# Kernel start reordered: token transposes, input loads and the squares behind the first norm; weight-sum steps of chunk 5 shifted

A Trainium2 kernel in raw Bass, reviewed for correctness before it was run.

## The reference

~~~python
import math
import jax, jax.numpy as jnp
from jax import lax
import numpy as np
D_MODEL = 1024
BATCH = 1
SEQ = 256
DEPTH = 1
DEC_BATCH = 8
DEC_SEQ = 1
PAST_LEN = 2048
PAGE_SIZE = 128
CONV_DIM = D_MODEL
CONV_W = 3
HEAD_DIM = 64
N_HEADS = D_MODEL // HEAD_DIM
N_KV = max(N_HEADS // 8, 1)
GROUP = N_HEADS // N_KV
WINDOW = 128
ATTN_BLOCK = 128
ATTN_SCALE = HEAD_DIM ** -0.5
N_BUCKETS = 32
MAX_DISTANCE = 128
NEG_INF = -1e30
N_EXPERTS = 32
TOP_K = 4
D_EXPERT = D_MODEL
SWIGLU_ALPHA = 1.702
SWIGLU_LIMIT = 7.0
MOE_BLOCK = 128
EPS = 1e-5
IN_SPLITS = (CONV_DIM, CONV_DIM, CONV_DIM, N_HEADS * HEAD_DIM, N_KV * HEAD_DIM, N_KV * HEAD_DIM, D_MODEL, D_MODEL)
IN_DIM = sum(IN_SPLITS)
kernel_name = 'hybrid_shortconv_swa_moe_step'
def rmsnorm(x, w):
    xf = x.astype(jnp.float32)
    y = xf * lax.rsqrt(jnp.mean(xf * xf, axis=-1, keepdims=True) + EPS) * w.astype(jnp.float32)
    return y.astype(x.dtype)
def t5_bucket(rel):
    n = jnp.maximum(rel, 0)
    max_exact = N_BUCKETS // 2
    nf = jnp.maximum(n, 1).astype(jnp.float32)
    large = max_exact + (jnp.log(nf / max_exact) / math.log(MAX_DISTANCE / max_exact) * (N_BUCKETS - max_exact)).astype(jnp.int32)
    large = jnp.minimum(large, N_BUCKETS - 1)
    return jnp.where(n < max_exact, n, large)
def causal_short_conv(u, prefix, w):
    T = u.shape[1]
    full = jnp.concatenate([prefix.astype(u.dtype), u], axis=1)
    out = full[:, 0:T] * w[0]
    for j in range(1, CONV_W):
        out = out + full[:, j:j + T] * w[j]
    return out, full[:, -(CONV_W - 1):]
def attn_core(qb, kk, vv, rel, valid, rel_bias, sinks):
    Q, S = rel.shape
    s = jnp.einsum('bnqkgd,bnskd->bnkgqs', qb, kk).astype(jnp.float32) * ATTN_SCALE
    bias = rel_bias[t5_bucket(rel)].astype(jnp.float32)
    s = s + bias.transpose(2, 0, 1).reshape(N_KV, GROUP, Q, S)
    s = jnp.where(valid[None, :, None, None], s, NEG_INF)
    sink = jnp.broadcast_to(sinks.astype(jnp.float32).reshape(N_KV, GROUP, 1, 1), s.shape[:-1] + (1,))
    p = jax.nn.softmax(jnp.concatenate([s, sink], axis=-1), axis=-1)[..., :-1]
    return jnp.einsum('bnkgqs,bnskd->bnqkgd', p.astype(vv.dtype), vv)
def window_attention_prompt(q, k, v, rel_bias, sinks):
    b, T = q.shape[:2]
    nb = T // ATTN_BLOCK
    qb = q.reshape(b, nb, ATTN_BLOCK, N_KV, GROUP, HEAD_DIM)
    kb = k.reshape(b, nb, ATTN_BLOCK, N_KV, HEAD_DIM)
    vb = v.reshape(b, nb, ATTN_BLOCK, N_KV, HEAD_DIM)
    pad = ((0, 0), (1, 0), (0, 0), (0, 0), (0, 0))
    kk = jnp.concatenate([jnp.pad(kb, pad)[:, :-1], kb], axis=2)
    vv = jnp.concatenate([jnp.pad(vb, pad)[:, :-1], vb], axis=2)
    rel = jnp.arange(ATTN_BLOCK)[:, None] + ATTN_BLOCK - jnp.arange(2 * ATTN_BLOCK)[None, :]
    k_pos = (jnp.arange(nb) * ATTN_BLOCK)[:, None] - ATTN_BLOCK + jnp.arange(2 * ATTN_BLOCK)[None, :]
    valid = ((rel >= 0) & (rel < WINDOW))[None] & (k_pos >= 0)[:, None, :]
    out = attn_core(qb, kk, vv, rel, valid, rel_bias, sinks)
    w = min(WINDOW, T)
    return out.reshape(b, T, N_HEADS * HEAD_DIM), k[:, -w:], v[:, -w:]
def window_attention_sample(q, k, v, k_past, v_past, rel_bias, sinks):
    b, T = q.shape[:2]
    W = k_past.shape[1]
    kk = jnp.concatenate([k_past.astype(k.dtype), k], axis=1)
    vv = jnp.concatenate([v_past.astype(v.dtype), v], axis=1)
    rel = jnp.arange(T)[:, None] + W - jnp.arange(W + T)[None, :]
    valid = ((rel >= 0) & (rel < WINDOW))[None]
    out = attn_core(q.reshape(b, 1, T, N_KV, GROUP, HEAD_DIM), kk[:, None], vv[:, None], rel, valid, rel_bias, sinks)
    return out.reshape(b, T, N_HEADS * HEAD_DIM), kk[:, -W:], vv[:, -W:]
def moe_ffn(h, w_router, b_router, w_up, b_up, w_down, b_down):
    T, D = h.shape
    logits = jnp.einsum('td,de->te', h, w_router).astype(jnp.float32) + b_router.astype(jnp.float32)
    top_vals, top_idx = lax.top_k(logits, TOP_K)
    gates = jax.nn.softmax(top_vals, axis=-1)
    TK = T * TOP_K
    n_blocks = -(-TK // MOE_BLOCK) + N_EXPERTS
    n_rows = n_blocks * MOE_BLOCK
    flat_e = top_idx.reshape(TK)
    flat_tok = jnp.repeat(jnp.arange(T, dtype=jnp.int32), TOP_K)
    flat_g = gates.reshape(TK)
    order = jnp.argsort(flat_e)
    sorted_e = flat_e[order]
    counts = jnp.bincount(flat_e, length=N_EXPERTS)
    padded = (counts + MOE_BLOCK - 1) // MOE_BLOCK * MOE_BLOCK
    pad_end = jnp.cumsum(padded)
    pad_start = pad_end - padded
    start = jnp.cumsum(counts) - counts
    dest = pad_start[sorted_e] + jnp.arange(TK) - start[sorted_e]
    row_tok = jnp.full((n_rows,), T, jnp.int32).at[dest].set(flat_tok[order])
    row_gate = jnp.zeros((n_rows,), jnp.float32).at[dest].set(flat_g[order])
    block_expert = jnp.minimum(jnp.searchsorted(pad_end, jnp.arange(n_blocks) * MOE_BLOCK, side='right'), N_EXPERTS - 1)
    xs = jnp.concatenate([h, jnp.zeros((1, D), h.dtype)], axis=0)[row_tok].reshape(n_blocks, MOE_BLOCK, D)
    def expert_block(args):
        xb, e = args
        u = xb @ w_up[e] + b_up[e]
        glu = jnp.minimum(u[:, 0::2], SWIGLU_LIMIT)
        lin = jnp.clip(u[:, 1::2], -SWIGLU_LIMIT, SWIGLU_LIMIT)
        a = glu * jax.nn.sigmoid(SWIGLU_ALPHA * glu) * (lin + 1)
        return a @ w_down[e] + b_down[e]
    ys = lax.map(expert_block, (xs, block_expert))
    y = jax.ops.segment_sum(ys.reshape(n_rows, D).astype(jnp.float32) * row_gate[:, None], row_tok, num_segments=T + 1)[:T]
    return y.astype(h.dtype)
def trunk_layer(x, conv_prefix, k_past, v_past, rel_bias, attn_norm_w, w_in, conv_w, q_norm_w, k_norm_w, sinks,
                w_out, ffn_norm_w, w_router, b_router, w_up, b_up, w_down, b_down):
    b, T, _ = x.shape
    h = rmsnorm(x, attn_norm_w)
    proj = jnp.einsum('btd,de->bte', h, w_in)
    xin, bg, cg, q, k, v, g_conv, g_attn = jnp.split(proj, list(np.cumsum(IN_SPLITS)[:-1]), axis=-1)
    conv_out, conv_state = causal_short_conv(cg * xin, conv_prefix, conv_w)
    y_conv = bg * conv_out
    q = rmsnorm(q.reshape(b, T, N_HEADS, HEAD_DIM), q_norm_w)
    k = rmsnorm(k.reshape(b, T, N_KV, HEAD_DIM), k_norm_w)
    v = v.reshape(b, T, N_KV, HEAD_DIM)
    if k_past is None:
        y_attn, k_new, v_new = window_attention_prompt(q, k, v, rel_bias, sinks)
    else:
        y_attn, k_new, v_new = window_attention_sample(q, k, v, k_past, v_past, rel_bias, sinks)
    merged = jax.nn.sigmoid(g_conv) * y_conv + jax.nn.sigmoid(g_attn) * y_attn
    x = x + jnp.einsum('bte,ed->btd', merged, w_out)
    h2 = rmsnorm(x, ffn_norm_w)
    x = x + moe_ffn(h2.reshape(b * T, D_MODEL), w_router, b_router, w_up, b_up, w_down, b_down).reshape(b, T, D_MODEL)
    return x, conv_state, k_new, v_new
def setup_inputs(seed: int = 0) -> dict:
    key = jax.random.key(seed)
    ks = jax.random.split(key, 24)
    def nrm(k, shape, s):
        return jax.random.normal(k, shape, jnp.float32) * s
    win_buf = min(WINDOW, PAST_LEN)
    return {
        'x_prompt': nrm(ks[0], (BATCH, SEQ, D_MODEL), 1.0),
        'x_sample': nrm(ks[1], (DEC_BATCH, DEC_SEQ, D_MODEL), 1.0),
        'state_conv': nrm(ks[2], (DEPTH, DEC_BATCH, CONV_W - 1, CONV_DIM), 1.0),
        'cache_k_win': nrm(ks[3], (DEPTH, DEC_BATCH, win_buf, N_KV, HEAD_DIM), 1.0),
        'cache_v_win': nrm(ks[4], (DEPTH, DEC_BATCH, win_buf, N_KV, HEAD_DIM), 1.0),
        'rel_bias': nrm(ks[5], (N_BUCKETS, N_HEADS), 0.5),
        'attn_norm_w': 1.0 + nrm(ks[6], (DEPTH, D_MODEL), 0.01),
        'w_in': nrm(ks[7], (DEPTH, D_MODEL, IN_DIM), D_MODEL ** -0.5),
        'conv_w': nrm(ks[8], (DEPTH, CONV_W, CONV_DIM), CONV_W ** -0.5),
        'q_norm_w': 1.0 + nrm(ks[9], (DEPTH, HEAD_DIM), 0.01),
        'k_norm_w': 1.0 + nrm(ks[10], (DEPTH, HEAD_DIM), 0.01),
        'sinks': nrm(ks[11], (DEPTH, N_HEADS), 0.5),
        'w_out': nrm(ks[12], (DEPTH, D_MODEL, D_MODEL), D_MODEL ** -0.5),
        'ffn_norm_w': 1.0 + nrm(ks[13], (DEPTH, D_MODEL), 0.01),
        'w_router': nrm(ks[14], (DEPTH, D_MODEL, N_EXPERTS), D_MODEL ** -0.5),
        'b_router': nrm(ks[15], (DEPTH, N_EXPERTS), 0.01),
        'w_up': nrm(ks[16], (DEPTH, N_EXPERTS, D_MODEL, 2 * D_EXPERT), D_MODEL ** -0.5),
        'b_up': nrm(ks[17], (DEPTH, N_EXPERTS, 2 * D_EXPERT), 0.01),
        'w_down': nrm(ks[18], (DEPTH, N_EXPERTS, D_EXPERT, D_MODEL), D_EXPERT ** -0.5),
        'b_down': nrm(ks[19], (DEPTH, N_EXPERTS, D_MODEL), 0.01),
    }
def reference(x_prompt, x_sample, state_conv, cache_k_win, cache_v_win, rel_bias, attn_norm_w, w_in, conv_w,
              q_norm_w, k_norm_w, sinks, w_out, ffn_norm_w, w_router, b_router, w_up, b_up, w_down, b_down):
    xp, xs = x_prompt, x_sample
    p_conv, p_k, p_v, s_conv, s_k, s_v = [], [], [], [], [], []
    for l in range(DEPTH):
        lw = (attn_norm_w[l], w_in[l], conv_w[l], q_norm_w[l], k_norm_w[l], sinks[l], w_out[l],
              ffn_norm_w[l], w_router[l], b_router[l], w_up[l], b_up[l], w_down[l], b_down[l])
        zero_prefix = jnp.zeros((xp.shape[0], CONV_W - 1, CONV_DIM), xp.dtype)
        xp, c1, k1, v1 = trunk_layer(xp, zero_prefix, None, None, rel_bias, *lw)
        xs, c2, k2, v2 = trunk_layer(xs, state_conv[l], cache_k_win[l], cache_v_win[l], rel_bias, *lw)
        p_conv.append(c1); p_k.append(k1); p_v.append(v1)
        s_conv.append(c2); s_k.append(k2); s_v.append(v2)
    return (xp, xs, jnp.stack(p_conv), jnp.stack(p_k), jnp.stack(p_v), jnp.stack(s_conv), jnp.stack(s_k), jnp.stack(s_v))
_drawn_inputs = setup_inputs
def setup_inputs(seed=0):
    import zlib
    import numpy as np
    out = dict(_drawn_inputs(seed))
    spreads = {}
    factors = {'q_norm_w': 8.0,
     'k_norm_w': 4.485,
     'sinks': 41.36,
     'b_up': 8.0,
     'b_down': 8.0,
     'b_router': 2.928}
    for name, (base, spread) in spreads.items():
        noise = np.random.default_rng([zlib.crc32(name.encode()), seed]).standard_normal(out[name].shape)
        drawn = base * np.exp(spread * noise) if base else spread * noise
        out[name] = __import__('jax').numpy.asarray(drawn.astype(out[name].dtype))
    for name, factor in factors.items():
        out[name] = (out[name] * factor).astype(out[name].dtype)
    return out
~~~

## The kernel before

This version passed the check below.

Parts that the change does not touch are left out, as marked.

~~~python
from contextlib import ExitStack
import numpy as np
import concourse.bass as bass
from concourse import mybir
from concourse.alu_op_type import AluOpType as ALU
F32 = mybir.dt.float32
BF16 = mybir.dt.bfloat16
I32 = mybir.dt.int32
ACT = mybir.ActivationFunctionType
AX = mybir.AxisListType
D = 1024
SEQ, DEC = 256, 8
NT = SEQ + DEC
KT = D // 128
HD, NKV, GROUP = 64, 2, 8
NH = NKV * GROUP
WIN = 128
REV = 4 * WIN + 1
NBUCKET, MAXDIST = 32, 128
NE, TOPK = 32, 4
FF = 1024
EPS = 1e-5
NEG = -1e30
ALPHA, LIMIT = 1.702, 7.0
TOK = [(0, 128), (128, 128), (256, DEC)]
CAP = 64
PASSES = -(-NT // CAP)
PAIRS = NE // 2
SLOTS = 6
SLOT = 4096
W_IN_CHUNKS, W_OUT_CHUNKS = 13, 2
FIRST_CHUNKS = W_IN_CHUNKS + W_OUT_CHUNKS
ROWS = 4
UP_CHUNKS, DOWN_CHUNKS = 4, 2
PAIR_CHUNKS = UP_CHUNKS + DOWN_CHUNKS
SINGLE = {10: 0, 11: 1}
FIRST_PLACE = {0: 0, 1: 1, 2: 2, 3: 3, 4: 4, 5: 5, 6: 6, 7: 7, 8: 0, 9: 1}
FIRST_ORDER = [0, 1, 11, 2, 3, 10, 7, "8a", 4, "6a", 5, "6b", "refill"]
AHEAD = 7
FIRST_PIECES = [1, 1, 1, 1, 1, 1, 2, 2, 3, 3, 1, 1]
MOVED_BEFORE = {9: 1, 12: 2, 13: 3}
HALF_FREED = FIRST_CHUNKS + 1
FREED = {j: HALF_FREED + n + 1 for n, j in enumerate(FIRST_PLACE)}
UNIT = [1, 2, 3, 0]
UNITS_KEPT = len(UNIT)
ODD, EVEN = 0, -PAIR_CHUNKS
assert 2 * PAIR_CHUNKS % UNITS_KEPT == 0
PAIRS2_TURNS = 2 * PAIR_CHUNKS // UNITS_KEPT
HALF_PAIRS = (1, 2)
PAIR1_FREED = HALF_FREED + len(FIRST_PLACE)
LOOP_FREED = PAIR1_FREED + 2 * PAIR_CHUNKS - PAIR_CHUNKS
SEVEN = (2, 3, 5, 6, 7, 9, 10, 11, 12)
EARLY_SIDES = (2, 3, 5)
RING = [(what, c) for c in range(FIRST_CHUNKS) for what in (("w", "s") if c in SEVEN else ("w",))]
# ... lines 55 to 63 left out
XIN, BG, CG, QC, KC_, VC_, GC, GA = 0, 1024, 2048, 3072, 4096, 4224, 4352, 5376
C_ID, C_IOTA, C_SEL, C_BLK, C_TRI, C_ONE, C_BUCKET, C_N = 0, 128, 193, 227, 355, 483, 611, 739
V_ANORM, V_FNORM, V_CONV, V_QN, V_KN, V_N = 0, 8, 16, 40, 41, 42
def constants():
    c = np.zeros((128, C_N), np.float32)
    p = np.arange(128)
    c[:, C_ID:C_ID + 128] = np.eye(128)
# ... lines 71 to 89 left out
TILES = tile_list()
CHUNK_COL = {"q": QC, "cg": CG, "xin": XIN, "bg": BG, "gc": GC, "ga": GA}
UNITS = [(0, 0), (1, 0), (1, 4), (0, 4)]
WIDTH = [WIN, WIN + 32]
UNIT_STEPS = [(slot(3, 2), slot(3, 4), slot(3, 4), slot(3, 6), slot(3, 6), slot(5, 4), slot(5, 6)),
# ... lines 95 to 97 left out
SECOND_TURNS = (slot(7, 0), slot(9, 3))
SPLIT_STEPS = [slot(9, 6), slot(10, 1), slot(10, 4)]
CONV_STEP = slot(10, 2)
SIDE_STEPS = [1, 1, 1, 1, slot(9, 0)]
STATE_TAP_STEPS = [14, slot(7, 4)]
FIRST_TAP_STEPS = [15, 16, 17, 17, 30, 31, 32, 33]
TAP_STEPS = [16, 17, slot(5, 0), slot(5, 0), 31, 32, 33, slot(9, 0)]
SIDE_MOVES = [slot(5, 2), slot(5, 4), slot(6, 0)]
SUM_STEPS = {2: (3, 3, 4, 4),
             3: (slot(2, 0), slot(2, 2), slot(2, 4), slot(3, 0)),
             5: (14, 15, 17, slot(5, 0)),
             6: (slot(5, 3), slot(5, 5), slot(6, 0), slot(6, 1)),
             7: (slot(6, 4), slot(6, 6), slot(7, 2), slot(7, 3)),
             9: (slot(7, 5), slot(7, 6), slot(7, 6), 30),
             10: (31, slot(9, 0), slot(9, 1), slot(9, 2)),
             11: (slot(10, 0), slot(10, 1), slot(10, 3), slot(10, 4)),
             12: (slot(11, 2), slot(11, 3), slot(12, 1), slot(12, 2))}
def moves(u):
    blocks = [(0, qi, kj) for qi in range(4) for kj in range(4) if qi + kj >= 3]
    if UNITS[u][0]:
# ... lines 118 to 124 left out
MOVED, SYNC_MOVED = ([16 * sum(len(moves_of(v, q)) for v in range(u + 1)) for u in range(len(UNITS))] for q in range(2))
BIAS_MOVES = 12
SPLITS = 3
# ... lines 128 to 180 left out
STEPS = plan()
V_TURNED, K_TURNED, CACHE_TURNED, QUERIES_MOVED, CONV_TURNED = 1, 2, 3, 4, 5
TURNS = [(0, 0), (1, 0), (0, 1), (1, 1)]
RAW_TILES = 2
COLS = [(2, 0, 8), (0, 0, 4), (0, 4, 4), (1, 0, 4), (1, 4, 2), (1, 6, 2)]
BRANCH = [("out", (2, 0)), ("out", (0, 0)), ("x_cols", 0), ("rms", 2), ("out", (0, 1)), ("x_cols", 1), ("logits", 2),
# ... lines 187 to 190 left out
FILLS_OF = {"slot": 0, "sides": 0, "sums": 0, "half": 0, "tile": 0, "square_in": 0, "side_move": 0, "q_inverse": 0, "first_tap": 0, "taps": 0, "state_taps": 0, "split": 0, "qknorm": 0, "scores": 0, "bias": 0, "exp": 0, "norm": 0, "turn": 0, "peak": 0, "s_norm": 0, "s_exp": 0, "out": 0, "rms": 0,
# ... lines 192 to 197 left out
PRE_FILLS = _n
PAIR_FILLS = 10
FIRST_FILLS, LAST_FILLS, REGATHER = 6, 7, 4
PAIR_BASE = PRE_FILLS + FIRST_FILLS - PAIR_FILLS
MAIN_FILLS = PRE_FILLS + FIRST_FILLS + PAIR_FILLS * (PAIRS - 2) + LAST_FILLS
OVER_BASE = MAIN_FILLS + REGATHER - PAIR_FILLS * PAIRS
OUTPUTS = [(0, 0), (1, 0), (0, 1), (1, 1)]
EARLY = {0: 2, 1: 2, 2: 2, 3: 2, 4: 2, 5: 4, 6: 2, 7: 2, 8: 2, 9: 2, 10: 2, 11: 2}
LAST_ROWS = {7: (2, 2), 8: (2, 2), 9: (2, 2), 10: (2, 2), 11: (2, 1, 1)}
HN_HALVES = [(0, 0), (1, 0), (0, 1), (1, 1)]
BY_ACT = ("cg", "gc", "ga", "q")
PLAIN = ("cg", "q")
TILE_FULL, DVE_TILES, ACT_TILES = {}, {}, {}
FULL, DVE_READ, ACT_DONE, GATED, GATED_BEFORE, UNITS_BEFORE = {}, {}, {}, {}, {}, {}
LAST = SEVEN[-1]
# ... lines 213 to 249 left out
AFTER_XIN = [c for c in SEVEN if STEPS.index(("slot", (c, 0))) > STEPS.index(("sides", 4))]
# ... lines 251 to 254 left out
VECS = 4
class Count:
    def __init__(self, sem, base=0):
        self.sem, self.n = sem, base
    def next(self):
        self.n = self.n + 1
        return self.n
def build(nc, x_prompt, x_sample, state_conv, cache_k, cache_v, rel_bias, attn_norm_w, w_in, conv_w, q_norm_w,
          k_norm_w, sinks, w_out, ffn_norm_w, w_router, b_router, w_up, b_up, w_down, b_down, consts,
          y_prompt, y_sample, conv_prompt, k_prompt, v_prompt, conv_sample, k_sample, v_sample):
    with ExitStack() as ctx:
        def sb(name, shape, dt=F32):
            return ctx.enter_context(nc.sbuf_tensor(name, shape, dt))
        def sem(name):
            return ctx.enter_context(nc.semaphore(name))
        ring = sb("ring", [128, SLOTS, SLOT])
        x = sb("x", [128, 3, D])
        hn = sb("hn", [128, 3, D])
        cst = sb("cst", [128, C_N])
        rows = sb("rows", [128, 128])
# ... lines 275 to 288 left out
        AREA = 8 * NT * 4 + KT * (NT + 2) + 2 * NT + 8 * sum(WIDTH) + 8 * WIDTH[1] + 2048 + KT * NT // 4
# ... lines 290 to 311 left out
        probT = one.take(2048).rearrange("p (b h q) -> p b h q", b=2, h=8)
        hn_flat = hn[:].rearrange("p m d -> p (m d)")
        k_cache = ya.rearrange("p k n -> p (k n)")[:, 0:1024].rearrange("p (b f) -> p b f", b=DEC)
        v_cache = hn_flat[:, 1024:2048].rearrange("p (b f) -> p b f", b=DEC)
# ... lines 316 to 318 left out
        s_q = conv_row[:, 772:836].rearrange("p (m r) -> p m r", m=2)
        s_prob = hn[:, 2, 0:512].rearrange("p (kv m s) -> p kv m s", kv=NKV, m=2)
        s_probT = hn[:, 2, 512:1024].rearrange("p (kv m r) -> p kv m r", kv=NKV, m=2)
        state_rows = conv_row[:, 0:KT * 32]
        state_blocks = conv_row[:, KT * 32:2 * KT * 32]
# ... lines 324 to 326 left out
        k_new, v_new = yc[:, 3, 0:32], yc[:, 3, 32:64]
        conv_blocks = hn[:, 1, 0:KT * 32]
        sprobT = sb("sprobT", [128, 128])
        stage = [hn[:, 0, :], conv_row[:]]
        xrow = conv_row
        x1_cols = conv_row.rearrange("p (k n) -> p k n", k=KT)
        xsT = hn[:, 2, :].rearrange("p (k s) -> p k s", k=KT)
        late = x[:, 2, :]
        xs_row = keys[96:96 + DEC, :]
        bias_up = keys.bitcast(BF16)
        BASE = 2 * KT * NT - SLOT
        at = [BASE + n * SLOT for n in range(4)]
        single = [area[:, at[2]:at[2] + SLOT], area[:, at[3]:at[3] + SLOT]]
        raw_up, raw_down = hn[:, 2, 0:512], hn[:, 2, 512:768]
        up_parts = conv_row[:, 0:768].bitcast(BF16).rearrange("p (c f) -> p c f", c=3)
        down_high = conv_row[:, 768:1024].bitcast(BF16).rearrange("p (c f) -> p c f", c=2)
        down_parts = [down_high[:, 0], down_high[:, 1], hn[:, 2, 768:896].bitcast(BF16)]
        two = Area(at[2])
        aT = two.take(512).rearrange("p (r s) -> p r s", r=ROWS)
# ... lines 346 to 365 left out
        NPOS = PASSES * NE + 2
# ... lines 367 to 375 left out
        def hn_part(m, c, half):
            if c == 2:
                return hn_low[:, m, 512 * half:512 * half + 512]
            return hn[:, m, :].bitcast(BF16)[:, 1024 * half + 512 * c:1024 * half + 512 * c + 512]
        def first_place(j):
            if j in SINGLE:
# ... lines 382 to 406 left out
        flag_f32 = sb("flag_f32", [1, 1])
        zeros = table[0].rearrange("p h s -> p (h s)")[:, 0:256].bitcast(BF16)
        rev_sb = prob.rearrange("p h s -> p (h s)")[0:NH, 0:3 * WIN]
        rev_down = prob.rearrange("p h s -> p (h s)")[0:NH, 3 * WIN:4 * WIN]
        rev_sink = prob.rearrange("p h s -> p (h s)")[0:NH, 4 * WIN:REV]
        rev_all = prob.rearrange("p h s -> p (h s)")[0:NH, 0:REV]
        ident = cst[:, C_ID:C_ID + 128]
        pA = ctx.enter_context(nc.psum_tensor("pA", [128, 2048], F32))
        pB = ctx.enter_context(nc.psum_tensor("pB", [128, 2, 512], F32))
        pM = ctx.enter_context(nc.psum_tensor("pM", [128, 2, 512], F32))
        early_sig = pM[:, (PRE_FILLS + 1) % 2, :]
        rev_dram = nc.dram_tensor("rev_scratch", (NH, REV), F32, kind="Internal")
        x_loaded = [[sem(f"x_loaded{m}{h}") for h in range(2)] for m in range(2)]
        x_sample_loaded = sem("x_sample_loaded")
        ident_loaded = sem("ident_loaded")
        ident_cleared = sem("ident_cleared")
        consts_loaded = sem("consts_loaded")
        anorm_loaded = sem("anorm_loaded")
        kv_loaded = [sem("kv_loaded0"), sem("kv_loaded1")]
        q_half_loaded = sem("q_half_loaded")
        vecs_loaded = sem("vecs_loaded")
        rb_loaded = sem("rb_loaded")
        fnorm_loaded = sem("fnorm_loaded")
        sink_loaded = sem("sink_loaded")
# ... lines 431 to 446 left out
        cleared = sem("cleared")
        norm_sq = sem("norm_sq")
        norm_in = sem("norm_in")
        norm_rt = sem("norm_rt")
        norm_inv = sem("norm_inv")
        x_halves = sem("x_halves")
        raw_dve = sem("raw_dve")
        raw_act = sem("raw_act")
# ... lines 455 to 543 left out
        HALF = NT // 2
        K2 = KT // 2
        t1, r1, w_, c_, s_ = (b.rearrange("p (a n) -> p a n", a=2) for b in (tmp[:, 0, :], tmp[:, 1, :], rt[:], kT, vT))
        bank_x, bank_y = pB[:, 0, 0:NT], pB[:, 1, 0:NT]
        bank_u, bank_v = pA[:, 1024:1024 + NT], pA[:, 1536:1536 + NT]
        b11, b12 = hT[:, 0:K2, 0:HALF], hT[:, 0:K2, HALF:NT]
        b21, b22 = hT[:, K2:KT, 0:HALF], hT[:, K2:KT, HALF:NT]
        side1 = qT[:, 0:2, :].rearrange("p k n -> p (k n)").rearrange("p (k n) -> p k n", k=K2)
        side2 = qT[:, 2:4, :].rearrange("p k n -> p (k n)").rearrange("p (k n) -> p k n", k=K2)
        side4 = hn[:, 1, 256:256 + K2 * HALF].rearrange("p (k n) -> p k n", k=K2)
        early1 = yc[:, 4:6, :].rearrange("p k n -> p (k n)").rearrange("p (k n) -> p k n", k=K2)
        early2 = yc[:, 6:8, :].rearrange("p k n -> p (k n)").rearrange("p (k n) -> p k n", k=K2)
# ... lines 556 to 588 left out
        def first_xs(n):
            return pB[:, n, 0:256] if n < 2 else pA[:, 512 * n:512 * n + 256]
        def half_out(n):
            return pB[:, 0, 0:256] if n else pA[:, 1536:1792]
        def last_down(a, h):
            rows_ = slice(64 - 64 * a, 128 - 64 * a)
            return pA[rows_, 512:768] if h else pB[rows_, 1, 0:256]
        def last_sums(m, a):
            if m:
                return pA[:, 1024 + 512 * a:1536 + 512 * a]
            return pB[:, 0, :] if a else pA[:, 0:512]
        def quarters_of(row, a):
            return row.rearrange("p (h a c) -> p h a c", h=2, a=2)[:, :, a]
# ... lines 602 to 614 left out
                    return [(dst[:, k:k + 4, h], w[:, k:k + 4, col + 512 * h:col + 512 * h + 256])
                            for k in (0, 4) for h in range(2)]
                return [(dst[:, :, h], w[:, :, col + 512 * h:col + 512 * h + 256]) for h in range(2)]
            col = CHUNK_COL[kind] + t * 128
            dst = ring[:, place(c), :].rearrange("p (k n) -> p k n", k=KT)
            return [(dst[:, k:k + 4], w[:, k:k + 4, col:col + 512]) for k in (0, 4)]
        @block.sync
        def _(sp):
            sp.dma_start(x[:, 0, 0:512], x_prompt[0, 0:128, 0:512]).then_inc(x_loaded[0][0], 16)
            sp.dma_start(x[0:DEC, 2, :], x_sample.rearrange("b t d -> (b t) d")).then_inc(x_sample_loaded, 16)
            sp.dma_start(x[:, 0, 512:D], x_prompt[0, 0:128, 512:D]).then_inc(x_loaded[0][1], 16)
            for n, (dst, src) in enumerate(w_in_chunk(0)):
                sp.dma_start(dst, src).then_inc(kv_loaded[n], 16)
            for row, src in ((V_QN, q_norm_w), (V_KN, k_norm_w)):
                sp.dma_start(rows[row:row + 1, :].rearrange("a (h d) -> a h d", h=2),
                             bass.AP(src.tensor, src.offset, [[0, 1], [0, 2], [1, HD]])).then_inc(vecs_loaded, 16)
            sp.dma_start(rb[:], rel_bias).then_inc(rb_loaded, 16)
            for n, (dst, src) in enumerate(w_in_chunk(1)):
                sp.dma_start(dst, src).then_inc((q_half_loaded, ring_full[place(1)])[n // 2], 16)
# ... lines 634 to 684 left out
            for j in FIRST_ORDER:
# ... lines 686 to 700 left out
                elif j == "8a":
                    sp.wait_ge(norm_sq, 3)
                    sp.wait_ge(stored, 16 * 11)
                    sp.dma_start(hn_flat[:, 0:2 * D], rows_of(4, 0)[:, 0:2 * D]).then_inc(first_loaded[8], 16)
# ... lines 705 to 801 left out
                        pair(q * (PAIRS // 2) + h, 0, h * 2)
                        pair(q * (PAIRS // 2) + h, 1, h * 2 + 1)
                store(OVER_BASE + PAIR_FILLS * PAIRS * PASSES - 5)
                sp.wait_ge(final_stored, 16 * 14)
        @block.gpsimd
        def _(pool):
            nc.gpsimd.memset(ident, 0.0).then_inc(ident_cleared, 1)
            pool.wait_ge(ident_cleared, 1)
            nc.gpsimd.affine_select(out=ident, in_=ident, pattern=[[-1, 128]], compare_op=ALU.not_equal, fill=1.0,
                                    base=0, channel_multiplier=1).then_inc(ident_loaded, 1)
            pool.wait_ge(cleared, 1)
            for q in range(4):
                pool.dma_start(state_rows[32 * q:32 * q + 2 * DEC].rearrange("p (t r) -> p t r", r=32),
                               state_conv.rearrange("b j (t q r) -> q (b j) t r", q=4, r=32)[q]).then_inc(state_loaded, 16)
            pool.wait_ge(misc_free, FILL["bias_table", 0])
            pool.wait_ge(sink_col_loaded, 16)
            pool.dma_start(rev_dram[:, :], rev_all).then_inc(rev_stored, 16)
            for q in range(4):
                pool.dma_start(k_cache[32 * q:32 * q + 32].rearrange("p b (a r) -> p (b a) r", r=32),
# ... lines 821 to 895 left out
                rows_ = slice(32 * c, 32 * c + 32)
                for q in range(4):
                    part = slice(32 * q, 32 * q + 32)
                    pool.dma_start(bias_up[rows_, 512 * q:512 * q + 512], up_parts[part, c]).then_inc(bias_moved, 16)
                    pool.dma_start(bias_down[rows_, 256 * q:256 * q + 256], down_parts[c][part]).then_inc(bias_moved, 16)
            pool.wait_ge(stored, 16 * 11)
        @block.scalar
        def _(act):
            act.dma_start(x[:, 1, 0:512], x_prompt[0, 128:256, 0:512]).then_inc(x_loaded[1][0], 16)
            act.dma_start(rows[V_ANORM:V_ANORM + KT, :], attn_norm_w.rearrange("(k p) -> k p", p=128)).then_inc(anorm_loaded, 16)
            act.dma_start(x[:, 1, 512:D], x_prompt[0, 128:256, 512:D]).then_inc(x_loaded[1][1], 16)
            act.dma_start(rows[V_FNORM:V_FNORM + KT, :], ffn_norm_w.rearrange("(k p) -> k p", p=128)).then_inc(vecs_loaded, 16)
            act.dma_start(rows[V_CONV:V_CONV + 3 * KT, :], conv_w.rearrange("j (k p) -> (j k) p", p=128)).then_inc(vecs_loaded, 16)
            act.wait_ge(cleared, 1)
            nc.scalar.activation(stat[:, 63:64], stat[:, 62:63], ACT.Sqrt)
            act.wait_ge(x_loaded[1][0], 16)
            nc.scalar.activation(hn[:, 1, 0:512], x[:, 1, 0:512], ACT.Square, accum_out=stat[:, 1:2])
            act.wait_ge(x_sample_loaded, 16)
            nc.scalar.activation(hn[0:DEC, 2, :], x[0:DEC, 2, :], ACT.Square, accum_out=stat[0:DEC, 2:3])
            def raw_columns(h):
                act.wait_ge(x_halves, 2 * h + 2)
                for k in range(4):
                    o = 1024 + 512 * h + 128 * k
                    ins = nc.scalar.activation(xw[:, 4 * h + k, 128:256], pA[:, o:o + 128], ACT.Copy,
                                               scale=cols[:, V_ANORM + 4 * h + k:V_ANORM + 4 * h + k + 1])
                ins.then_inc(raw_act, 1)
            act.wait_ge(misc_free, FILL["anorm", 0])
            raw_columns(0)
            raw_columns(1)
            act.wait_ge(x_loaded[1][1], 16)
            nc.scalar.activation(hn[:, 1, 512:D], x[:, 1, 512:D], ACT.Square, accum_out=stat[:, 4:5]).then_inc(norm_sq, 1)
            act.wait_ge(norm_in, 1)
            nc.scalar.activation(stat[:, 8:11], stat[:, 8:11], ACT.Sqrt).then_inc(norm_rt, 1)
            act.dma_start(rev_sink, sinks.rearrange("(h a) -> h a", a=1)).then_inc(sink_col_loaded, 16)
            for kv in range(NKV):
                act.dma_start(sink[:, kv, :],
                              bass.AP(sinks.tensor, sinks.offset + kv * GROUP, [[0, 128], [1, GROUP]])).then_inc(sink_loaded, 16)
            sigs = 0
            for what, a in STEPS:
                if what == "square_in":
# ... lines 936 to 942 left out
                    src = kT if a == 0 else qT[:, a - 1, :]
                    nc.scalar.activation(squares[a], src, ACT.Square).then_inc(sq_ready, 1)
                elif what == "qknorm":
                    act.wait_ge(misc_free, FILL["square", 0])
# ... lines 947 to 1010 left out
                elif what == "exp":
                    width = WIDTH[UNITS[a][0]]
                    act.wait_ge(prob_biased, a + 1)
                    for h in range(8):
                        nc.scalar.activation(prob[:, h, 0:width], prob[:, h, 0:width], ACT.Exp,
                                             bias=stat[:, 16 + h:17 + h], accum_out=stat[:, 24 + h:25 + h])
                    nc.scalar.activation(stat[:, 32:40], stat[:, 32:40], ACT.Exp).then_inc(exp_done, 1)
                elif what == "norm":
# ... lines 1019 to 1031 left out
                elif what == "s_exp":
                    act.wait_ge(sexp_in, 1)
                    for r in range(4):
                        row = s_prob[:, r // 2, r % 2]
                        nc.scalar.activation(row, row, ACT.Exp, bias=stat[:, 48 + r:49 + r], accum_out=stat[:, 52 + r:53 + r])
                    nc.scalar.activation(stat[:, 56:60], stat[:, 56:60], ACT.Exp).then_inc(sexp_done, 1)
            halves = norms = 0
            for what, a in BRANCH:
                if what == "out":
# ... lines 1041 to 1047 left out
                    for h in ((0, 1) if a == 2 else (half,)):
                        halves += 1
                        act.wait_ge(x_added, halves)
                        f = slice(512 * h, 512 * h + 512)
                        ins = nc.scalar.activation(hn[0:r, 2 if a else 0, f], x[0:r, a, f], ACT.Square,
                                                   accum_out=stat[0:r, 2 * a + h:2 * a + h + 1])
                    if h == 1:
                        ins.then_inc(norm_sq, 1)
                elif what == "half":
                    halves += 1
                    act.wait_ge(x_added, halves)
                    f = slice(512 + 256 * a, 768 + 256 * a)
                    ins = nc.scalar.activation(hn[:, 2, f], x[:, 1, f], ACT.Square, accum_out=stat[:, 3 + a:4 + a])
                    if a == 1:
                        ins.then_inc(norm_sq, 1)
                elif what == "rms":
                    r = TOK[a][1]
# ... lines 1065 to 1067 left out
                    if a == 2:
                        act.wait_ge(rms_ready, norms)
                        nc.scalar.activation(hn[0:r, a, :], x[0:r, a, :], ACT.Copy,
                                             scale=stat[0:r, 12 + a:13 + a]).then_inc(hn_ready, 1)
            for n, a in enumerate((2, 0, 1)):
# ... lines 1073 to 1080 left out
            def hn_split(n):
                m, h = HN_HALVES[n]
                src = hn[:, m, 512 * h:512 * h + 512]
                if n:
                    act.wait_ge(hn_parts, n)
# ... lines 1086 to 1090 left out
            def pair(g, kind):
                turned = (early_aT if kind == "first" else aT).rearrange("p r s -> p (r s)")
                for e in range(2):
# ... lines 1094 to 1101 left out
                    if e == 0:
# ... lines 1103 to 1105 left out
                        act.wait_ge(aT_full, 2 * g + 1)
                        nc.scalar.activation(turned, pA[:, 0:512], ACT.Copy).then_inc(aT_ready, 1)
                act.wait_ge(aT_full, 2 * g + 2)
                if kind == "whole":
                    turned = last_aT.rearrange("p r s -> p (r s)")
                nc.scalar.activation(turned, pA[:, 1024:1536], ACT.Copy).then_inc(aT_ready, 1)
                if kind == "first":
                    act.wait_ge(rms_ready, 3)
                    for m in range(2):
                        nc.scalar.activation(hn[:, m, :], x[:, m, :], ACT.Copy, scale=stat[:, 12 + m:13 + m]).then_inc(hn_ready, 1)
                if kind == "whole":
                    act.wait_ge(down_done, 2 * g + 1)
# ... lines 1118 to 1163 left out
        def _(dve):
            V = nc.vector
# ... lines 1166 to 1170 left out
            def misc_bank():
                n = misc.next()
                dve.wait_ge(misc_full, n)
                return pM[:, (n - 1) % 2, :]
            V.memset(zeros, 0.0).then_inc(warm_ready, 1)
            V.memset(stat[:], 0.0)
            V.memset(state_rows, 0.0)
# ... lines 1178 to 1187 left out
            def weighted(k0, nk, t0, r, src):
                return V.tensor_tensor(xw[:, k0:k0 + nk, t0:t0 + r], src.rearrange("p (k n) -> p k n", k=nk),
                                       cols[:, V_ANORM + k0:V_ANORM + k0 + nk].unsqueeze(2).to_broadcast([128, nk, r]),
                                       ALU.mult)
            def squared(h):
                f = slice(512 * h, 512 * h + 512)
                dve.wait_ge(x_loaded[0][h], 16)
                return V.scalar_tensor_tensor(out=hn[:, 0, f], in0=x[:, 0, f], scalar=1.0, in1=x[:, 0, f],
                                              op0=ALU.mult, op1=ALU.mult, accum_out=stat[:, 3 * h:3 * h + 1])
            def finish(c, name):
                nonlocal freed
# ... lines 1199 to 1283 left out
            for what, a in STEPS:
                if what == "slot":
                    seven(*a)
                elif what == "sums":
                    add_weights(*a)
                elif what == "sides":
                    if a in (0, 1, 3):
                        dve.wait_ge(h_ready, KT + (0, 1, 1, 2)[a])
                    side, x0, x1 = ((early1, b12, b11), (early2, b22, early1), (side3[0], b22, b12),
                                    (early4, in_pairs(b21), in_pairs(early2)), (side3[1], b22, b12))[a]
                    V.tensor_tensor(side, x0, x1, ALU.subtract).then_inc(h_ready, 1)
                elif what == "anorm":
                    V.tensor_copy(cols[:, V_ANORM:V_ANORM + KT], misc_bank()[:, 0:KT]).then_inc(misc_free, 1)
                    dve.wait_ge(misc_free, FILL["anorm", 0])
                elif what == "s_cols":
                    weighted(0, KT, SEQ, DEC, misc_bank()[:, 0:KT * DEC]).then_inc(misc_free, 1)
                    squared(0)
                    dve.wait_ge(x_halves, 1)
                    weighted(0, 4, 0, 128, pA[:, 0:512]).then_inc(raw_dve, 1)
                    ins = squared(1)
                    dve.wait_ge(x_halves, 3)
                    weighted(4, 4, 0, 128, pA[:, 512:1024]).then_inc(raw_dve, 1)
                    dve.wait_ge(raw_dve, 2)
                    dve.wait_ge(norm_sq, 1)
                    link(V.tensor_tensor(stat[:, 8:11], stat[:, 0:3], stat[:, 3:6], ALU.add))
                    V.tensor_scalar(stat[:, 8:11], stat[:, 8:11], 1.0 / D, EPS, ALU.mult, ALU.add).then_inc(norm_in, 1)
                    dve.wait_ge(norm_rt, 1)
                    V.reciprocal(stat[:, 12:15], stat[:, 8:11]).then_inc(norm_inv, 1)
                elif what == "vectors":
                    V.tensor_copy(cols[:, V_FNORM:], misc_bank()[:, V_FNORM:V_N]).then_inc(misc_free, 1)
                    dve.wait_ge(misc_free, FILL["vectors", 0])
                elif what == "bias_table":
# ... lines 1316 to 1414 left out
                elif what == "bias":
# ... lines 1416 to 1424 left out
                    for kv in range(NKV):
                        ins = V.scalar_tensor_tensor(
                            out=prob[:, 4 * kv:4 * kv + 4, 0:width],
                            in0=pA[:, 4 * keys * kv:4 * keys * kv + 4 * keys].rearrange("p (t s) -> p t s", t=4)[:, :, 0:width],
                            scalar=HD ** -0.5, in1=table[q][:, 4 * kv:4 * kv + 4, :],
                            op0=ALU.mult, op1=ALU.add)
# ... lines 1431 to 1518 left out
            for what, a in BRANCH:
                if what == "out":
                    a, half = a
                    r = TOK[a][1]
                    for h in ((0, 1) if a == 2 else (half,)):
                        xs = x[0:r, a, 512 * h:512 * h + 512]
                        if a < 2:
                            fulls += 1
                            dve.wait_ge(out_full, fulls)
                            o = 1024 * a + 512 * h
                            V.tensor_tensor(xs, pA[:, o:o + 512], xs, ALU.add).then_inc(x_added, 1)
                            continue
                        if h == 0:
# ... lines 1532 to 1538 left out
                elif what == "rms":
                    r = TOK[a][1]
                    norms += 1
                    dve.wait_ge(norm_sq, 1 + norms)
                    s1 = stat[0:r, 2 * a + 1:2 * a + 2]
                    if a == 1:
# ... lines 1545 to 1653 left out
            LINKS = 4
            def pair(g, i, kind):
# ... lines 1656 to 1663 left out
                def bank(k):
                    dve.wait_ge(misc_full, base + (k + 1))
                    return pM[:, (parity + k) % 2, :]
                u = pA[:].rearrange("p (e f two) -> p two e f", e=2, two=2)
# ... lines 1668 to 1726 left out
                if kind in ("steady", "second", "last"):
                    dve.wait_ge(misc_free, base)
                    if kind == "second":
                        hn_split(0)
# ... lines 1731 to 1763 left out
                elif kind == "first":
                    activate(0)
                    V.tensor_reduce(stat[:, 60:61], bank(0)[:, 0:NE], AX.X, ALU.max).then_inc(misc_free, 1)
                    dve.wait_ge(misc_free, base + 1)
                    V.tensor_scalar(flag_f32[:], stat[0:1, 60:61], float(CAP), None, ALU.is_gt).then_inc(total_over, 1)
                    dve.wait_ge(total_over, 1)
# ... lines 1770 to 1788 left out
                else:
                    dve.wait_ge(misc_free, base)
                    activate(0)
                    next_picks()
# ... lines 1793 to 1820 left out
        def _(pe):
# ... lines 1822 to 1826 left out
            def matmul(out, w, m, start=True, stop=True):
                return pe.matmul(out, w, m, start=start, stop=stop, skip_group_check=True)
            def tr(out, src):
                return pe.transpose(out, src, ident[0:src.shape[0], 0:src.shape[0]])
            def columns(n, src, b):
                m, k0, nk = COLS[n]
                r = TOK[m][1]
                mms = [tr(b[:, r * k:r * k + r], src[0:r, m, 128 * (k0 + k):128 * (k0 + k) + 128]) for k in range(nk)]
                mms[-1].then_inc(misc_full, 1)
                return mms[0]
            def keep_busy(w, m, n):
                for _ in range(n):
                    matmul(pB[:, 0, 0:m.shape[1]], w, m)
# ... lines 1840 to 1900 left out
                        else:
                            w_k = w[:, k]
                        mm = matmul(b[:, HALF * n:HALF * n + HALF], w_k[:, 128 * n:128 * n + 128],
                                    m[:, k // 2, k % 2] if s == 6 and early else m[:, k, :],
                                    start=(first and n == k == 0), stop=(k == K2 - 1))
                        if s == n == k == 0:
                            mm.then_inc(ring_free, 1)
                mm.then_inc(tile_full, 1)
            pe.wait_ge(warm_ready, 1)
            keep_busy(zeros[:, 0:128], zeros, 12)
            pe.wait_ge(ident_loaded, 1)
            pe.wait_ge(anorm_loaded, 16)
            for what, a in STEPS:
                if what == "anorm":
                    tr(misc_bank()[:, 0:KT], rows[V_ANORM:V_ANORM + KT, :]).then_inc(misc_full, 1)
                elif what == "s_cols":
                    b = misc_bank()
                    pe.wait_ge(x_sample_loaded, 16)
                    for k in range(KT):
                        mm = tr(b[:, DEC * k:DEC * k + DEC], x[0:DEC, 2, 128 * k:128 * k + 128])
                    mm.then_inc(misc_full, 1)
                    for m, h in TURNS:
                        pe.wait_ge(x_loaded[m][h], 16)
                        for k in range(4 * h, 4 * h + 4):
                            o = 1024 * m + 128 * k
                            mm = tr(pA[:, o:o + 128], x[:, m, 128 * k:128 * k + 128])
                        mm.then_inc(x_halves, 1)
                elif what == "rstd":
                    b = misc_bank()
                    pe.wait_ge(norm_inv, 1)
                    for m, (t0, r) in enumerate(TOK):
                        mm = matmul(b[:, t0:t0 + r], stat[0:r, 12 + m:13 + m].to_broadcast([r, 128]), ident[0:r, 0:r])
                    mm.then_inc(misc_full, 1)
                elif what == "vectors":
                    pe.wait_ge(vecs_loaded, 16 * VECS)
                    tr(misc_bank()[:, 0:V_N], rows[0:V_N, :]).then_inc(misc_full, 1)
                elif what == "bias_table":
                    pe.wait_ge(rb_loaded, 16)
# ... lines 1939 to 2005 left out
                elif what == "scores":
# ... lines 2007 to 2013 left out
                    for t in range(4):
                        for kv in range(NKV):
                            s = slice(HD * kv, HD * kv + HD)
                            o = 4 * keys * kv + t * keys
                            if q == 0:
                                mm = matmul(pA[:, o:o + keys], qT[s, t0 + t, 0:128], kR[s, SEQ - keys:])
                                continue
                            for qi in range(4):
                                r = slice(32 * qi, 32 * qi + 32)
                                mm = matmul(pA[r, o:o + WIDTH[1]], qT[s, t0 + t, 128 + 32 * qi:160 + 32 * qi],
                                            kR[s, 96 - 32 * qi:96 - 32 * qi + WIDTH[1]])
                    mm.then_inc(scores_full, 1)
# ... lines 2026 to 2048 left out
                elif what == "s_turn":
                    b = misc_bank()
                    pe.wait_ge(sprob_ready, 1)
                    for r in range(4):
                        mm = tr(b[:, 128 * r:128 * r + 128], s_prob[:, r // 2, r % 2])
                    mm.then_inc(misc_full, 1)
                elif what == "s_values":
# ... lines 2056 to 2067 left out
            def out_part(a, n, k0, k1):
# ... lines 2069 to 2071 left out
                for k in range(k0, k1):
                    if a == n == 0 and k == KT - 2:
                        pe.wait_ge(sig_used, GATED[LAST, "c21"])
                    elif a == n == 0 and k == KT - 4:
                        pe.wait_ge(sig_used, GATED[LAST, "c11"])
                    mm = matmul(pA[:, o:o + 512], yc[:, k, t0:t0 + r], w[:, k], start=(k == 0), stop=(k == KT - 1))
                return mm
            def half_part(n, k0, k1):
# ... lines 2080 to 2228 left out
            def pair(g, pairs2, odd, kind, halves=False, pair1=False, pair2=False, left_over=None):
# ... lines 2230 to 2232 left out
                def bank(k):
                    pe.wait_ge(misc_free, base + (k - 1))
                    return pM[:, (parity + k) % 2, :]
                def loaded(j, whole=False):
# ... lines 2237 to 2258 left out
                def up(j, freed=False):
# ... lines 2260 to 2266 left out
                    elif j in (0, 2):
                        pe.wait_ge(misc_free, base - 1 + j // 2 - (1 if pair1 else 0))
                    w = loaded(j)
                    for k in (2 * c, 2 * c + 1):
# ... lines 2271 to 2413 left out
                def first_expert_sums():
                    pe.wait_ge(misc_free, base + 6)
                    pe.wait_ge(y_first, 1)
                    for a in range(2):
# ... lines 2418 to 2569 left out
_INS = ["x_prompt", "x_sample", "state_conv", "cache_k_win", "cache_v_win", "rel_bias", "attn_norm_w", "w_in",
        "conv_w", "q_norm_w", "k_norm_w", "sinks", "w_out", "ffn_norm_w", "w_router", "b_router", "w_up", "b_up",
        "w_down", "b_down"]
_BY_LAYER = set(_INS) - {"x_prompt", "x_sample", "rel_bias"}
_OUTS = [(1, SEQ, D), (DEC, 1, D), (1, 1, 2, D), (1, 1, WIN, NKV, HD), (1, 1, WIN, NKV, HD),
         (1, DEC, 2, D), (1, DEC, WIN, NKV, HD), (1, DEC, WIN, NKV, HD)]
def kernel(**inputs):
# ... lines 2577 to 2580 left out
    for name in _INS:
        a = np.ascontiguousarray(inputs[name])
        arrays["in_" + name] = a
        ap = nc.dram_tensor("in_" + name, a.shape, F32, kind="ExternalInput").ap()
        args.append(ap[0] if name in _BY_LAYER else ap)
    arrays["in_consts"] = constants()
    args.append(nc.dram_tensor("in_consts", (128, C_N), F32, kind="ExternalInput").ap())
    for n, shape in enumerate(_OUTS):
        args.append(nc.dram_tensor(f"out_{n}", shape, F32, kind="ExternalOutput").ap())
# ... lines 2590 to 2593 left out
~~~

## The change

The change shortens the lead-in of the fused layer. The 16 transposes of the prompt tokens run on TensorE as soon as the identity and each half of `x` are present, no longer behind the norm weights and the sample columns. The small sample load moves to the ACT queue behind the prompt halves. ACT squares both halves of the second token block early, while VectorE takes both halves of the first block before `anorm` and the eight sample rows after its weighted columns. Two weight sums of chunk 5 move to less crowded steps, and the warm-up drops from 12 matmuls to 8.

~~~diff
--- before.py
+++ after.py
@@ -104,9 +104,9 @@
 TAP_STEPS = [16, 17, slot(5, 0), slot(5, 0), 31, 32, 33, slot(9, 0)]
 SIDE_MOVES = [slot(5, 2), slot(5, 4), slot(6, 0)]
 SUM_STEPS = {2: (3, 3, 4, 4),
              3: (slot(2, 0), slot(2, 2), slot(2, 4), slot(3, 0)),
-             5: (14, 15, 17, slot(5, 0)),
+             5: (14, 15, 16, slot(5, 2)),
              6: (slot(5, 3), slot(5, 5), slot(6, 0), slot(6, 1)),
              7: (slot(6, 4), slot(6, 6), slot(7, 2), slot(7, 3)),
              9: (slot(7, 5), slot(7, 6), slot(7, 6), 30),
              10: (31, slot(9, 0), slot(9, 1), slot(9, 2)),
@@ -417,9 +417,9 @@
         early_sig = pM[:, (PRE_FILLS + 1) % 2, :]
         rev_dram = nc.dram_tensor("rev_scratch", (NH, REV), F32, kind="Internal")
         x_loaded = [[sem(f"x_loaded{m}{h}") for h in range(2)] for m in range(2)]
         x_sample_loaded = sem("x_sample_loaded")
-        ident_loaded = sem("ident_loaded")
+        ident_made = sem("ident_made")
         ident_cleared = sem("ident_cleared")
         consts_loaded = sem("consts_loaded")
         anorm_loaded = sem("anorm_loaded")
         kv_loaded = [sem("kv_loaded0"), sem("kv_loaded1")]
@@ -620,9 +620,8 @@
             return [(dst[:, k:k + 4], w[:, k:k + 4, col:col + 512]) for k in (0, 4)]
         @block.sync
         def _(sp):
             sp.dma_start(x[:, 0, 0:512], x_prompt[0, 0:128, 0:512]).then_inc(x_loaded[0][0], 16)
-            sp.dma_start(x[0:DEC, 2, :], x_sample.rearrange("b t d -> (b t) d")).then_inc(x_sample_loaded, 16)
             sp.dma_start(x[:, 0, 512:D], x_prompt[0, 0:128, 512:D]).then_inc(x_loaded[0][1], 16)
             for n, (dst, src) in enumerate(w_in_chunk(0)):
                 sp.dma_start(dst, src).then_inc(kv_loaded[n], 16)
             for row, src in ((V_QN, q_norm_w), (V_KN, k_norm_w)):
@@ -807,9 +806,9 @@
         def _(pool):
             nc.gpsimd.memset(ident, 0.0).then_inc(ident_cleared, 1)
             pool.wait_ge(ident_cleared, 1)
             nc.gpsimd.affine_select(out=ident, in_=ident, pattern=[[-1, 128]], compare_op=ALU.not_equal, fill=1.0,
-                                    base=0, channel_multiplier=1).then_inc(ident_loaded, 1)
+                                    base=0, channel_multiplier=1).then_inc(ident_made, 1)
             pool.wait_ge(cleared, 1)
             for q in range(4):
                 pool.dma_start(state_rows[32 * q:32 * q + 2 * DEC].rearrange("p (t r) -> p t r", r=32),
                                state_conv.rearrange("b j (t q r) -> q (b j) t r", q=4, r=32)[q]).then_inc(state_loaded, 16)
@@ -901,18 +900,19 @@
             pool.wait_ge(stored, 16 * 11)
         @block.scalar
         def _(act):
             act.dma_start(x[:, 1, 0:512], x_prompt[0, 128:256, 0:512]).then_inc(x_loaded[1][0], 16)
+            act.dma_start(x[:, 1, 512:D], x_prompt[0, 128:256, 512:D]).then_inc(x_loaded[1][1], 16)
             act.dma_start(rows[V_ANORM:V_ANORM + KT, :], attn_norm_w.rearrange("(k p) -> k p", p=128)).then_inc(anorm_loaded, 16)
-            act.dma_start(x[:, 1, 512:D], x_prompt[0, 128:256, 512:D]).then_inc(x_loaded[1][1], 16)
+            act.dma_start(x[0:DEC, 2, :], x_sample.rearrange("b t d -> (b t) d")).then_inc(x_sample_loaded, 16)
             act.dma_start(rows[V_FNORM:V_FNORM + KT, :], ffn_norm_w.rearrange("(k p) -> k p", p=128)).then_inc(vecs_loaded, 16)
             act.dma_start(rows[V_CONV:V_CONV + 3 * KT, :], conv_w.rearrange("j (k p) -> (j k) p", p=128)).then_inc(vecs_loaded, 16)
             act.wait_ge(cleared, 1)
             nc.scalar.activation(stat[:, 63:64], stat[:, 62:63], ACT.Sqrt)
             act.wait_ge(x_loaded[1][0], 16)
             nc.scalar.activation(hn[:, 1, 0:512], x[:, 1, 0:512], ACT.Square, accum_out=stat[:, 1:2])
-            act.wait_ge(x_sample_loaded, 16)
-            nc.scalar.activation(hn[0:DEC, 2, :], x[0:DEC, 2, :], ACT.Square, accum_out=stat[0:DEC, 2:3])
+            act.wait_ge(x_loaded[1][1], 16)
+            nc.scalar.activation(hn[:, 1, 512:D], x[:, 1, 512:D], ACT.Square, accum_out=stat[:, 4:5]).then_inc(norm_sq, 1)
             def raw_columns(h):
                 act.wait_ge(x_halves, 2 * h + 2)
                 for k in range(4):
                     o = 1024 + 512 * h + 128 * k
@@ -921,10 +921,8 @@
                 ins.then_inc(raw_act, 1)
             act.wait_ge(misc_free, FILL["anorm", 0])
             raw_columns(0)
             raw_columns(1)
-            act.wait_ge(x_loaded[1][1], 16)
-            nc.scalar.activation(hn[:, 1, 512:D], x[:, 1, 512:D], ACT.Square, accum_out=stat[:, 4:5]).then_inc(norm_sq, 1)
             act.wait_ge(norm_in, 1)
             nc.scalar.activation(stat[:, 8:11], stat[:, 8:11], ACT.Sqrt).then_inc(norm_rt, 1)
             act.dma_start(rev_sink, sinks.rearrange("(h a) -> h a", a=1)).then_inc(sink_col_loaded, 16)
             for kv in range(NKV):
@@ -1292,18 +1290,20 @@
                     side, x0, x1 = ((early1, b12, b11), (early2, b22, early1), (side3[0], b22, b12),
                                     (early4, in_pairs(b21), in_pairs(early2)), (side3[1], b22, b12))[a]
                     V.tensor_tensor(side, x0, x1, ALU.subtract).then_inc(h_ready, 1)
                 elif what == "anorm":
+                    squared(0)
+                    squared(1)
                     V.tensor_copy(cols[:, V_ANORM:V_ANORM + KT], misc_bank()[:, 0:KT]).then_inc(misc_free, 1)
                     dve.wait_ge(misc_free, FILL["anorm", 0])
                 elif what == "s_cols":
                     weighted(0, KT, SEQ, DEC, misc_bank()[:, 0:KT * DEC]).then_inc(misc_free, 1)
-                    squared(0)
                     dve.wait_ge(x_halves, 1)
                     weighted(0, 4, 0, 128, pA[:, 0:512]).then_inc(raw_dve, 1)
-                    ins = squared(1)
                     dve.wait_ge(x_halves, 3)
                     weighted(4, 4, 0, 128, pA[:, 512:1024]).then_inc(raw_dve, 1)
+                    V.scalar_tensor_tensor(out=hn[0:DEC, 2, :], in0=x[0:DEC, 2, :], scalar=1.0, in1=x[0:DEC, 2, :],
+                                           op0=ALU.mult, op1=ALU.mult, accum_out=stat[0:DEC, 2:3])
                     dve.wait_ge(raw_dve, 2)
                     dve.wait_ge(norm_sq, 1)
                     link(V.tensor_tensor(stat[:, 8:11], stat[:, 0:3], stat[:, 3:6], ALU.add))
                     V.tensor_scalar(stat[:, 8:11], stat[:, 8:11], 1.0 / D, EPS, ALU.mult, ALU.add).then_inc(norm_in, 1)
@@ -1906,10 +1906,16 @@
                         if s == n == k == 0:
                             mm.then_inc(ring_free, 1)
                 mm.then_inc(tile_full, 1)
             pe.wait_ge(warm_ready, 1)
-            keep_busy(zeros[:, 0:128], zeros, 12)
-            pe.wait_ge(ident_loaded, 1)
+            keep_busy(zeros[:, 0:128], zeros, 8)
+            pe.wait_ge(ident_made, 1)
+            for m, h in TURNS:
+                pe.wait_ge(x_loaded[m][h], 16)
+                for k in range(4 * h, 4 * h + 4):
+                    o = 1024 * m + 128 * k
+                    mm = tr(pA[:, o:o + 128], x[:, m, 128 * k:128 * k + 128])
+                mm.then_inc(x_halves, 1)
             pe.wait_ge(anorm_loaded, 16)
             for what, a in STEPS:
                 if what == "anorm":
                     tr(misc_bank()[:, 0:KT], rows[V_ANORM:V_ANORM + KT, :]).then_inc(misc_full, 1)
@@ -1918,14 +1924,8 @@
                     pe.wait_ge(x_sample_loaded, 16)
                     for k in range(KT):
                         mm = tr(b[:, DEC * k:DEC * k + DEC], x[0:DEC, 2, 128 * k:128 * k + 128])
                     mm.then_inc(misc_full, 1)
-                    for m, h in TURNS:
-                        pe.wait_ge(x_loaded[m][h], 16)
-                        for k in range(4 * h, 4 * h + 4):
-                            o = 1024 * m + 128 * k
-                            mm = tr(pA[:, o:o + 128], x[:, m, 128 * k:128 * k + 128])
-                        mm.then_inc(x_halves, 1)
                 elif what == "rstd":
                     b = misc_bank()
                     pe.wait_ge(norm_inv, 1)
                     for m, (t0, r) in enumerate(TOK):
~~~

## The check

The check is the build for the chip, then a run in the instruction-level simulator with its race detector on. The run must end, and the outputs must be finite and agree with the reference within bounds. The ways it can end:

A. it passes
B. a data race: two accesses to the same memory (SBUF, PSUM or DRAM) that nothing orders, a PSUM bank conflict among them
C. a semaphore race: a wait that different increments can meet, or an increment or clear that is not ordered with a wait and can change what the wait sees
D. deadlock or hang: instructions wait on each other for ever, whether the build finds the cycle, the simulator stops, or the run times out
E. NaN or inf turns up in an output or on the way
F. wrong values: finite, but they differ from the reference by more than the check allows
G. a read of memory that was never written or still holds another tile's data, or an access out of bounds
H. the build refuses the kernel: no space, an operand or instruction that the hardware rules do not allow, or a check of the builder such as low-precision accumulation
I. the chip stops the program with an error

## The review, before the run

**PE transposes into `pA`.** The moved loop follows `pe.wait_ge(ident_made, 1)` and waits `x_loaded[m][h]` for 16 on each half. Its order is still `TURNS`, so `x_halves` reaches 1, 2, 3, 4 for (0,0), (1,0), (0,1), (1,1). DVE waits for 1 and 3 and ACT for 2 and 4, which match. Each half fills its own bank (columns 0, 1024, 512, 1536), so PE never writes a bank being read. The warm-up uses `pB`, and nothing shown touches `pA` earlier. Safe.

**Progress.** PE now waits only for `warm_ready`, loads and the identity before `anorm`. DVE's `squared(0)` and `squared(1)` wait only for SP loads. ACT's early square waits for its own queue's load. No cycle appears. The misc fill counts do not change, because these transposes never used a misc bank.

**Sample load.** The load is issued from ACT and still adds 16 to `x_sample_loaded`. PE waits for it before the sample transposes. DVE has no direct wait, but `misc_bank()` for `s_cols` waits on `misc_full` from those transposes, so the load is ordered by transitivity. Safe.

**ACT statistics.** `stat[:, 1:2]` and `stat[:, 4:5]` are both written by the time `norm_sq` reaches 1. There is still one increment there, so later waits such as `norm_sq, 3` keep their meaning.

**First-block statistics.** `squared(0)` and `squared(1)` precede the `anorm` copy. That copy increments `misc_free`, and DVE waits for it, so columns 0 and 3 are complete before use. One doubt remains: they now write `stat` after `V.memset(stat[:], 0.0)` with no DVE-completion wait shown between. Formerly the `misc_free` wait came first. Omitted lines might hold a wait on `cleared`.

**Sample statistic: the least trusted place.** The new DVE order is:

1. `weighted(0, 4, ...)`, taking `raw_dve` to 1.
2. `weighted(4, 4, ...)`, taking `raw_dve` to 2.
3. The sample `V.scalar_tensor_tensor(... accum_out=stat[0:DEC, 2:3])`, with no increment.
4. `dve.wait_ge(raw_dve, 2)`, then `dve.wait_ge(norm_sq, 1)`.
5. `V.tensor_tensor(stat[:, 8:11], stat[:, 0:3], stat[:, 3:6], ALU.add)`.

Step 5 reads column 2, rows 0 to 7, which step 3 writes. The value 2 is reached when step 2 completes, so the wait says nothing about step 3. `norm_sq` now comes from ACT squares that have no part in the sample rows.

In the old code `squared(1)` stood before the second `weighted`, so the same wait covered every DVE square. The sample square was on ACT, before its `norm_sq` increment. The move left the sample statistic under neither protection.

Program order on VectorE does not close this. The Trainium skill's VectorE page says that the pipeline drain does not make a same-engine read-after-write safe, and reports stale statistics without a semaphore. The kernel agrees elsewhere. `link(...)` separates the next dependent pair, `sides` waits on its own `h_ready`, and `anorm` waits on its own `misc_free`. A race detector should report step 3 against step 5. An increment on step 3 with a DVE wait on it, for instance through `link`, would repair it.

**`SUM_STEPS[5]`.** The last sum moves from `slot(5, 0)` to `slot(5, 2)`. Other chunks place their last sum as late as `slot(c, 3)`, but chunk 5 is in `EARLY_SIDES`, and `add_weights` is not shown. A small deadlock risk remains.

**Other.** Column 5 of `stat` is still zero from the memset, so the sample sum is arithmetically right. `hn[0:DEC, 2, :]` is scratch here, and later users come after `norm_in`. The rename to `ident_made` is consistent in every line shown.

Chances: A 11%, B 76%, C 2%, D 5%, E 1%, F 2%, G 1%, H 2%, I 0%.

Forecast: B

## The result

The version failed with a data race.

~~~text
RaceCondition: Single-core race (core 0)
READ(stat) without proper synchronization with prior op WRITE(stat) which is DVE instruction #17, but this READ is only synchronized with DVE instructions through #16.
Prior Instruction I-1234 : DVE TensorScalarPtr out=[dt.float32@hn_set+2048:[[3072, 8], [1, 1024]], dt.float32@stat_set+2:[[64, 8], [1, 1]]] in=[dt.float32@x_set+2048:[[3072, 8], [1, 1024]], 1, dt.float32@x_set+2048:[[3072, 8], [1, 1024]]] op0=AluOpType.mult reverse0=False op1=AluOpType.mult reverse1=False apply_transpose=False is_tensor_scalar_addr=False is_scalar_tensor_tensor=True is_tensor_tensor_scan=False negate_second_output=False 
Current Instruction I-1237 : DVE TensorTensor wait:S[norm_sq]>=1 out=[dt.float32@stat_set+8:[[64, 128], [1, 3]]] in=[dt.float32@stat_set:[[64, 128], [1, 3]], dt.float32@stat_set+3:[[64, 128], [1, 3]]] op=AluOpType.add  update:S[dve_step]++1
~~~

## The repair

A later version passed the same check. Against the failing version:

~~~diff
--- before.py
+++ after.py
@@ -1295,20 +1295,20 @@
                     squared(1)
                     V.tensor_copy(cols[:, V_ANORM:V_ANORM + KT], misc_bank()[:, 0:KT]).then_inc(misc_free, 1)
                     dve.wait_ge(misc_free, FILL["anorm", 0])
                 elif what == "s_cols":
                     weighted(0, KT, SEQ, DEC, misc_bank()[:, 0:KT * DEC]).then_inc(misc_free, 1)
                     dve.wait_ge(x_halves, 1)
                     weighted(0, 4, 0, 128, pA[:, 0:512]).then_inc(raw_dve, 1)
                     dve.wait_ge(x_halves, 3)
                     weighted(4, 4, 0, 128, pA[:, 512:1024]).then_inc(raw_dve, 1)
-                    V.scalar_tensor_tensor(out=hn[0:DEC, 2, :], in0=x[0:DEC, 2, :], scalar=1.0, in1=x[0:DEC, 2, :],
-                                           op0=ALU.mult, op1=ALU.mult, accum_out=stat[0:DEC, 2:3])
+                    link(V.scalar_tensor_tensor(out=hn[0:DEC, 2, :], in0=x[0:DEC, 2, :], scalar=1.0, in1=x[0:DEC, 2, :],
+                                                op0=ALU.mult, op1=ALU.mult, accum_out=stat[0:DEC, 2:3]))
                     dve.wait_ge(raw_dve, 2)
                     dve.wait_ge(norm_sq, 1)
                     link(V.tensor_tensor(stat[:, 8:11], stat[:, 0:3], stat[:, 3:6], ALU.add))
                     V.tensor_scalar(stat[:, 8:11], stat[:, 8:11], 1.0 / D, EPS, ALU.mult, ALU.add).then_inc(norm_in, 1)
                     dve.wait_ge(norm_rt, 1)
                     V.reciprocal(stat[:, 12:15], stat[:, 8:11]).then_inc(norm_inv, 1)
                 elif what == "vectors":
                     V.tensor_copy(cols[:, V_FNORM:], misc_bank()[:, V_FNORM:V_N]).then_inc(misc_free, 1)
                     dve.wait_ge(misc_free, FILL["vectors", 0])
~~~

## Why

The fault is the sample square in the `s_cols` branch on VectorE. It has no semaphore increment, and its result is read by the next VectorE compute instruction. In code order the tail is:

1. `weighted(0, 4, 0, 128, pA[:, 0:512]).then_inc(raw_dve, 1)` completes and takes `raw_dve` to 1.
2. `weighted(4, 4, 0, 128, pA[:, 512:1024]).then_inc(raw_dve, 1)` completes and takes it to 2.
3. The `V.scalar_tensor_tensor` on `x[0:DEC, 2, :]` writes `stat[0:DEC, 2:3]` through `accum_out` and increments nothing.
4. `dve.wait_ge(raw_dve, 2)` and `dve.wait_ge(norm_sq, 1)`.
5. `V.tensor_tensor(stat[:, 8:11], stat[:, 0:3], stat[:, 3:6], ALU.add)` reads columns 0 to 5.

The value 2 proves that step 2 has completed. It proves nothing about step 3, which comes later. `norm_sq` now comes from ACT's square of the second prompt block, which has no tie to step 3.

The message fits this order. I-1234 is step 3: its input is `x_set+2048` over 8 rows of 1024, and it writes `stat_set+2`, which is column 2. I-1237 is step 5: it reads three columns from `stat_set` and three from `stat_set+3`, and it carries the `norm_sq` wait. The write is DVE instruction #17 and the read is synchronized only through #16. If the numbering follows program order, #16 is step 2, the last instruction covered by `raw_dve`.

The version before the change passed because both statistics were covered. `squared(1)` stood ahead of `weighted(4, 4, 0, 128, pA[:, 512:1024])`, so `raw_dve` at 2 covered it. The sample square ran on ACT ahead of the square that increments `norm_sq`. The change moved the sample square to VectorE and placed it after the last counted instruction.

The repair changes one call. It wraps step 3 in `link(...)`. The body of `link` is not printed, but the message shows the linked I-1237 with `update:S[dve_step]++1`. The next instruction, `V.tensor_scalar(stat[:, 8:11], ...)`, reads what that linked add wrote with no other wait between them. So `link` evidently increments `dve_step` on completion and makes VectorE wait for it. Step 5 then starts only after the accumulator output has landed. That is real ordering, and it cures the fault.

The rest of the change is untouched by the repair and passed with it: the moved PE transposes, the ACT-queue sample load, the early squares, the eight warm-up matmuls, the rename to `ident_made` and the new `SUM_STEPS[5]`. The squares that now follow the `stat` memset more closely passed too.

Placing the sample square ahead of step 2 should also put it under `raw_dve` at 2; not run. The evidence does not show what value step 5 would have read, since the detector stopped the run first.

## On a chip

Harm on the chip is likely: the Trainium skill's VectorE page reports stale reads when a statistic is the next Vector instruction's scalar operand with no semaphore between, although this pair, an accumulator output read as a tensor input, was not measured. By the code, a stale read would find the 0 left by `V.memset(stat[:], 0.0)` in the eight sample rows, so their scale would be about 1/sqrt(1e-5), or 316. Nothing shown ran on a chip, and a late `norm_sq` could hide the fault.

## The review in hindsight

The forecast was right, and it named the pair of instructions that the tool reported. The deciding step was "The value 2 is reached when step 2 completes, so the wait says nothing about step 3." It came from listing the VectorE instructions in order and asking which one each semaphore value stands for.

The comparison with the old order settled it further, because it showed that the sample statistic had lost its protection. The review also refused to let program order on one engine count as ordering. The repair it proposed, through `link`, is the one that passed.

Its two remaining doubts did not come true. The later version passed with the squares still in `anorm` after the memset and with the same `SUM_STEPS[5]`. Both had been marked as depending on lines left out, so neither is a flaw.

## What to carry to other kernels

When an instruction moves to another engine or past a counted increment, list which semaphore value covered its result before and which covers it now. A wait on a count says nothing about an instruction placed after the one whose increment completes that count. On VectorE, an accumulator output read by the next instruction needs its own completion wait or an explicit drain, because neither program order nor the automatic pipeline drain orders the two.
